# A change to a kernel

A Trainium2 kernel in raw Bass. Each change is traced through the code before it is run; then its result is given, and at the end why.

## The inputs

From the reference program:

~~~python
D_MODEL = 1024
BATCH = 1
SEQ = 512
DEPTH = 2
N_MIXERS = 2
N_RET_LAYERS = (DEPTH + 1) // 2
N_CONV_LAYERS = DEPTH // 2
RET_HEADS = 4
RET_DK = 256
RET_DV = 512
RET_QK = RET_HEADS * RET_DK
RET_V = RET_HEADS * RET_DV
RET_IN = 2 * RET_QK + 2 * RET_V
RET_CHUNK = 128
ROPE_BASE = 10000.0
CONV_WIDTH = 31
MOE_GROUPS = 4
MOE_EXPERTS_PER_GROUP = 8
MOE_EXPERTS = MOE_GROUPS * MOE_EXPERTS_PER_GROUP
MOE_TOPK = 2
MOE_FF = 512
MOE_BLOCK = 128
NORM_EPS = 1e-6
kernel_name = "hybrid_retention_conformer_hmoe"
_drawn_inputs = setup_inputs
def setup_inputs(seed: int = 0) -> dict:
    key = jax.random.key(seed)
    ks = iter(jax.random.split(key, 32))
    D = D_MODEL
    f32 = jnp.float32
    def nrm(shape, scale):
        return jax.random.normal(next(ks), shape, f32) * scale
    x = jax.random.normal(next(ks), (BATCH, SEQ, D), f32)
    offs = jax.random.randint(next(ks), (BATCH, 1), 0, 1024, dtype=jnp.int32)
    positions = (jnp.arange(SEQ, dtype=jnp.int32)[None, :] + offs).astype(jnp.int32)
    return {
        "x": x,
        "positions": positions,
        "norm_mix_g": 1.0 + nrm((DEPTH, D), 0.01),
        "norm_ffn_g": 1.0 + nrm((DEPTH, D), 0.01),
        "ret_w_in": nrm((N_RET_LAYERS, D, RET_IN), D ** -0.5),
        "ret_head_g": 1.0 + nrm((N_RET_LAYERS, RET_V), 0.01),
        "ret_w_out": nrm((N_RET_LAYERS, RET_V, D), RET_V ** -0.5),
        "conv_w_pw1": nrm((N_CONV_LAYERS, D, 2 * D), D ** -0.5),
        "conv_b_pw1": nrm((N_CONV_LAYERS, 2 * D), 0.01),
        "conv_w_dw": nrm((N_CONV_LAYERS, CONV_WIDTH, D), CONV_WIDTH ** -0.5),
        "conv_b_dw": nrm((N_CONV_LAYERS, D), 0.01),
        "conv_ln_g": 1.0 + nrm((N_CONV_LAYERS, D), 0.01),
        "conv_ln_b": nrm((N_CONV_LAYERS, D), 0.01),
        "conv_w_pw2": nrm((N_CONV_LAYERS, D, D), D ** -0.5),
        "conv_b_pw2": nrm((N_CONV_LAYERS, D), 0.01),
        "moe_w_rg": nrm((DEPTH, D, MOE_GROUPS), D ** -0.5),
        "moe_b_rg": nrm((DEPTH, MOE_GROUPS), 0.01),
        "moe_w_re": nrm((DEPTH, D, MOE_EXPERTS), D ** -0.5),
        "moe_b_re": nrm((DEPTH, MOE_EXPERTS), 0.01),
        "moe_w_gate": nrm((DEPTH, MOE_EXPERTS, D, MOE_FF), D ** -0.5),
        "moe_w_up": nrm((DEPTH, MOE_EXPERTS, D, MOE_FF), D ** -0.5),
        "moe_w_down": nrm((DEPTH, MOE_EXPERTS, MOE_FF, D), MOE_FF ** -0.5),
        "final_norm_g": 1.0 + nrm((D,), 0.01),
    }
def setup_inputs(seed=0):
    import zlib
    import numpy as np
    out = dict(_drawn_inputs(seed))
    spreads = {}
    factors = {'ret_head_g': 12.794,
     'conv_b_pw1': 3.908,
     'conv_b_dw': 3.539,
     'conv_ln_g': 33.315,
     'conv_ln_b': 32.31,
     'conv_b_pw2': 21.432,
     'moe_b_rg': 15.118,
     'final_norm_g': 32.057,
     'norm_ffn_g': 5.572,
     'moe_b_re': 4.593}
    for name, (base, spread) in spreads.items():
        noise = np.random.default_rng([zlib.crc32(name.encode()), seed]).standard_normal(out[name].shape)
        drawn = base * np.exp(spread * noise) if base else spread * noise
        out[name] = jnp.asarray(drawn.astype(out[name].dtype))
    for name, factor in factors.items():
        out[name] = (out[name] * factor).astype(out[name].dtype)
    return out
~~~

## The kernel

This version passes the check below. Parts that the changes do not touch are left out, as marked.

~~~python
from contextlib import ExitStack
import numpy as np
import concourse.bass as bass
from concourse import mybir
ALU = mybir.AluOpType
ACT = mybir.ActivationFunctionType
F32 = mybir.dt.float32
F32R = mybir.dt.float32r
I32 = mybir.dt.int32
U32 = mybir.dt.uint32
AX = mybir.AxisListType.X
P = 128
S = 512
D = 1024
NT = S // P
KT = D // P
HEADS, DK, DV = 4, 256, 512
# ... lines 18 to 21 left out
NE = NG * NPG
FF = 512
NL = 2
EPS = 1e-6
BLK = 32
QW = D // 4
GRP = 8
NBLK = 72
BIG = 1.0e6
# ... lines 31 to 36 left out
C_INV, C_QOFF, C_REV4, C_REV32, C_A = 584, 585, 586, 590, 622
C_EYE, NCONST = 630, 662
G_MIX, G_FFN, G_HEAD, B_PW1, B_DW, LN_G, LN_B, W_DW = 0, 16, 32, 48, 64, 72, 80, 88
# ... lines 40 to 49 left out
class Link:
    def __init__(self, eng, sem):
        self.eng, self.sem, self.n = eng, sem, 0
    def sent(self, ins):
        ins.then_inc(self.sem, 1)
        self.n = self.n + 1
    def wait(self):
        self.eng.wait_ge(self.sem, self.n)
    def done(self, ins):
# ... lines 59 to 65 stand in the diff
        def sem(name):
            return ctx.enter_context(nc.semaphore(name))
        def sems(name, n):
            return [sem(f"{name}{i}") for i in range(n)]
        def next_tensor():
            return -(-nc.sbuf_base // 32) * 32
        ps = ctx.enter_context(nc.psum_tensor("ps", [P, 8, 512], F32))
# ... lines 73 to 76 left out
        hT = sb("hT", [P, KT, S])
        area_a_at = next_tensor()
        area_a = sb("area_a", [P, 4096])
        area_b_at = next_tensor()
        area_b = sb("area_b", [P, KT * (S + PAD)])
        area_c_at = next_tensor()
        area_c = sb("area_c", [P, 6144])
        trig_at = next_tensor()
        trig = sb("trig", [P, 2, S])
        const = sb("const", [P, NCONST])
        par = sb("par", [P, NPAR])
        wr = sb("wr", [P, NL, KT, NG + NE])
        bias_2 = sb("bias_2", [P, D])
        bias_r = sb("bias_r", [P, NL, NG + NE])
# ... lines 91 to 99 stand in the diff
        hg = sb("hg", [P, QW])
        hgT = sb("hgT", [P, KT, BLK])
        sg_e = sb("sg_e", [P, P])
        a_e = sb("a_e", [P, P])
        aT_e = sb("aT_e", [P, P])
        def over(name, shape, under, words):
            return nc.alloc_sbuf_tensor_at(name, shape, F32R, offset=under + 4 * words)
# ... lines 107 to 109 left out
        hT_lo = over("hT_lo", [P, KT, S], ring_at, 5 * SLOT)
        oT_hi = over("oT_hi", [P, NT, S], area_a_at, 2048)
        oT_lo = over("oT_lo", [P, NT, S], area_c_at, 2048)
# ... lines 113 to 119 stand in the diff
        ss = small[:, 4:8]
        rt = small[:, 8:12]
        rstd = small[:, 12:16]
        group_exp = small[:, 48:64]
        expert_exp = small[:, 16:20]
# ... lines 125 to 139 left out
        z = area_c[:, 0:4096].rearrange("p (c s) -> p c s", c=KT)
        sig = area_c[:, 4096:5120].rearrange("p (b s) -> p b s", b=2)
        ln_root, ln_scale = sig[:, 0, :], sig[:, 1, :]
# ... lines 143 to 158 stand in the diff
        ranki, blki = room[:, 1816:1824].bitcast(I32), room[:, 1824:1832].bitcast(I32)
# ... lines 160 to 168 stand in the diff
        decay_loaded = sem("decay_loaded")
        par_loaded = sem("par_loaded")
# ... lines 171 to 177 stand in the diff
        root_ready = sem("root_ready")
# ... lines 179 to 185 left out
        combined = sem("combined")
# ... lines 187 to 201 left out
        def both(name):
            return sems(name, NL)
        wts_ready, rstd_ready, logitT_ready, logitT_mm, logit_mm, exp_arg, exp_ready, onehot_ready, rank_mm, cum_ready, spread_ready, idx_mm, idx_ready = (
# ... lines 205 to 217 stand in the diff
            return after_ret[s] + l * (16 * experts + in_conv[s])
# ... lines 219 to 229 left out
        def _(sp):
# ... lines 231 to 233 left out
            sp.dma_start(const[:, :], const_in).then_inc(const_loaded, 16)
# ... lines 235 to 264 left out
            for l in range(NL):
# ... lines 266 to 268 left out
                if l == 0:
                    load_slot(6, w_gu0[l, 2])
                    load_slot(7, w_gu1[l, 2])
# ... lines 272 to 279 stand in the diff
                        s_gu0, s_gu1, s_down = slots_of[n]
                        upto = sp.value_load(cum[0:1, bass.ds(DEPTH * turn + (n - 2), 1)], min_val=1, max_val=NBLK - 1)
# ... lines 282 to 284 left out
                        sp.wait_ge(gu_mm[l], upto)
                        load_slot(s_gu1, gu1_l[bass.ds(e * P, P), :])
                        sp.wait_ge(y_mm[l], upto)
                        load_slot(s_down, down_l[bass.ds(e * P, P), :])
                for e in range(LOOPED, NE):
# ... lines 290 to 293 left out
                    sp.wait_ge(gu_mm[l], upto)
                    load_slot(s_gu1, w_gu1[l, e])
                    sp.wait_ge(y_mm[l], upto)
                    load_slot(s_down, w_down[l, e])
                if l == 0:
                    total = sp.value_load(cum[0:1, NE:NE + 1], min_val=NE, max_val=NBLK - 1)
                    last = sp.value_load(cum[0:1, NE - 1:NE], min_val=1, max_val=NBLK - 1)
                    for j in range(4):
                        if j == 2:
                            sp.wait_ge(y_mm[l], last)
# ... lines 304 to 313 stand in the diff
                        load_slot(n, w_pw2[n])
# ... lines 315 to 334 left out
        def _(pool):
            def split_lo(n, place, s, at):
                pool.wait_ge(hi_ready, n + 1)
                nc.gpsimd.tensor_tensor(w_lo[:, place, :], ring[:, s, at:at + 512],
                                        w_hi[:, place, :].bitcast(F32), ALU.subtract).then_inc(lo_ready, 1)
            with pool.Fori(0, HEADS) as h:
# ... lines 341 to 353 stand in the diff
                            pool.wait_ge(z_ready, 2)
                            nc.gpsimd.tensor_tensor(z_sum, z[:, 0, :], z[:, 1, :], ALU.add).then_inc(z_summed, 1)
                            for c in (2, 3):
                                pool.wait_ge(z_ready, c + 1)
                                pool.wait_ge(z_summed, c - 1)
# ... lines 359 to 389 stand in the diff
            def norm_roots(n, x_ready):
                for i in range(NT):
                    x_ready(i)
                    link.done(nc.scalar.activation(xn[:, i, :], x[:, i, :], ACT.Square, accum_out=ss[:, i:i + 1]))
                    nc.scalar.activation(rt[:, i:i + 1], ss[:, i:i + 1], ACT.Sqrt, bias=eps,
                                         scale=1.0 / D).then_inc(root_ready, 1)
            def split_hi(n, place, s, at):
                act.wait_ge(tile_used, n + 1)
                nc.scalar.copy(w_hi[:, place, :], ring[:, s, at:at + 512]).then_inc(hi_ready, 1)
            def norm_hi(n, m, gain):
                for k in range(KT):
                    act.wait_ge(hT_mm, KT * n + k + 1)
                    nc.scalar.activation(hT_hi[:, k, :], ps[:, k, :], ACT.Copy,
                                         scale=par[:, gain + k:gain + k + 1]).then_inc(hThi_ready, 1)
            def turned_x(n):
                for k in range(0, KT, 2):
                    act.wait_ge(hT_mm, KT * n + k + 1)
                    nc.scalar.copy(hT[:, k, :], ps[:, k, :]).then_inc(hT_even, 1)
# ... lines 408 to 412 left out
            def expert_blocks(l):
                act.wait_ge(exp_arg[l], 1)
                nc.scalar.activation(group_exp, group_exp, ACT.Exp).then_inc(exp_ready[l], 1)
                act.wait_ge(exp_arg[l], 2)
# ... lines 417 to 434 stand in the diff
            for h in range(HEADS):
# ... lines 436 to 441 left out
                if h == 0:
# ... lines 443 to 447 left out
                    link.wait()
                    nc.scalar.activation(x_rt, x_ss, ACT.Sqrt, bias=eps, scale=1.0 / D).then_inc(x_root_ready, 1)
# ... lines 450 to 528 left out
        def _(pe):
# ... lines 530 to 549 left out
            def product(number, bank, weights_stand, operand=None, begin=True, last=True, tiles=range(TILES),
                        split=None, turned=None, done=None):
                tokens = operand or (hT_hi, hT_lo)
                for k in tiles:
# ... lines 554 to 562 left out
                    for m in range(4):
                        cols = slice(m * P, (m + 1) * P)
                        start, stop = begin and k == tiles[0], last and k == tiles[-1]
                        if weights_stand:
                            ins = three(ps[:, bank + m, :], [t[:, cols] for t in w], [t[:, row, :] for t in tokens],
                                        start, stop)
                        else:
                            ins = three(ps[:, bank + m, :], [t[:, row, cols] for t in tokens], w, start, stop)
                        if done is not None and k == tiles[-1] and m < 3:
                            ins.then_inc(done, 1)
                    ins.then_inc(tile_used, 1)
            def pick_rows(l, t):
                pe.wait_ge(rows_known[l], t + 1)
                if not (isinstance(t, int) and t == 0):
# ... lines 577 to 583 stand in the diff
            def turn_block(l, t):
                pe.wait_ge(staged[l], t + 1)
                for c in range(2):
                    last = nc.tensor.transpose(ps[:, 1, c * P:(c + 1) * P], hg[:, c * P:(c + 1) * P], ident)
                last.then_inc(t1_mm[l], 1)
            def route(l):
# ... lines 590 to 607 left out
                for i in range(NT):
# ... lines 609 to 620 stand in the diff
                pe.wait_ge(hgT_ready[l], t + 1)
                for n, (s, done) in enumerate(((s_gu0, gu_half), (s_gu1, gu_mm))):
                    pe.wait_ge(slot_loaded[s], 16 * turn + (expert_base(l, s) + 16))
                    for k in range(KT // 2):
                        for g in range(4):
                            last = nc.tensor.matmul(ps[32 * g:32 * g + 32, 2, 0:256], hgT[:, n * (KT // 2) + k, :],
                                                    gate_up[n][:, k, :, g * P:(g + 1) * P],
# ... lines 628 to 634 stand in the diff
                pe.wait_ge(aT_ready[l], t + 1)
# ... lines 636 to 645 stand in the diff
                        slots = slots_of[n]
                        first = pe.value_load(cum[0:1, bass.ds(DEPTH * turn + n, 1)], min_val=0, max_val=NBLK - 2)
                        after = pe.value_load(cum[0:1, bass.ds(DEPTH * turn + (n + 1), 1)], min_val=1, max_val=NBLK - 1)
                        with pe.Fori(first, after) as t:
                            one_block(l, t, turn, *slots)
                for e in range(LOOPED, NE):
                    first = pe.value_load(cum[0:1, e:e + 1], min_val=0, max_val=NBLK - 2)
# ... lines 653 to 658 stand in the diff
                pe.wait_ge(x_loaded[i], 16)
# ... lines 660 to 700 left out
                                turned=(4 * h if n == 0 else None))
# ... lines 702 to 707 stand in the diff
                    pe.wait_ge(u_ready, 2 * j - 2)
# ... lines 709 to 711 left out
            for m in range(ROUNDS):
                pe.wait_ge(u_ready, (6, 8)[m])
                for n in range(WIDTH - HELD[m]):
                    if n == 0 or n == DIAGS:
                        pe.wait_ge(diag_ready, KT if n == 0 else KT + 4)
                    for c in range(4):
                        for r in range(4):
                            rows, cols = square(r, c)
# ... lines 720 to 723 left out
                for c in range(4):
                    for r in range(4):
                        rows, cols = square(r, c)
                        last = nc.tensor.matmul(ps[cols, 4 * m + r, :], const[rows, C_EYE:C_EYE + BLK],
                                                held[m][rows, c, :], start=False, stop=True,
                                                tile_position=(32 * r, 32 * c))
# ... lines 730 to 748 left out
        def _(dve):
# ... lines 750 to 774 left out
            def first_max(l, scores, best, rev, n, oh, ready=None):
# ... lines 776 to 779 left out
                ins = V.tensor_tensor(oh, eq[:, :, 0:n], pick[:, :].unsqueeze(2).to_broadcast(shape), ALU.is_equal)
# ... lines 781 to 784 left out
            def know_rows(l, t):
                first = isinstance(t, int) and t == 0
                if not first:
                    dve.wait_ge(rows_known[l], t)
                    dve.wait_ge(pick_mm[l], t)
                dve.wait_ge(hot_step[l], 2 * t + 1)
                V.tensor_tensor(both_hot[:, :, :], const[:, C_MOD:C_MOD + BLK].unsqueeze(1).to_broadcast([P, 8, BLK]),
                                pos[:, :].unsqueeze(2).to_broadcast([P, 8, BLK]), ALU.is_equal) \
                    .then_inc(hot_step[l], 1)
                dve.wait_ge(hot_step[l], 2 * t + 2)
                V.tensor_tensor(block_rows[:, :, :], both_hot[:, 0:NT, :], both_hot[:, NT:2 * NT, :], ALU.add) \
                    .then_inc(rows_known[l], 1)
                V.tensor_scalar(pos[:, :], pos[:, :], -float(BLK), None, ALU.add).then_inc(hot_step[l], 1)
            def turned_block(l, t, gain):
                dve.wait_ge(t1_mm[l], t + 1)
                for c in range(2):
                    ins = V.tensor_tensor(
                        hgT[:, :, :].rearrange("p (q c) s -> p c q s", c=2)[:, c],
                        ps[:, 1, c * P:(c + 1) * P].rearrange("p (q s) -> p q s", q=4),
                        par[:, gain:gain + KT].rearrange("p (q c) -> p c q", c=2)[:, c].unsqueeze(2)
                        .to_broadcast([P, 4, BLK]), ALU.mult)
                ins.then_inc(hgT_ready[l], 1)
            def stage(l, t):
# ... lines 808 to 814 stand in the diff
                dve.wait_ge(logit_mm[l], 1)
# ... lines 816 to 820 left out
                link.wait()
# ... lines 822 to 833 left out
                link.wait()
# ... lines 835 to 840 left out
                link.done(V.scalar_tensor_tensor(out=le[:, :, :], in0=oh[:, 0:NT, :], scalar=-3.0 * FAR,
                                                 in1=le[:, :, :], op0=ALU.mult, op1=ALU.add))
# ... lines 843 to 848 stand in the diff
                link.done(V.tensor_scalar(blocks[:, :], count[:, :], 1.0, None, ALU.max))
                link.done(V.tensor_tensor_scan(upto[:, :], blocks[:, :], blocks[:, :], 0.0, ALU.add, ALU.bypass))
# ... lines 851 to 860 left out
                V.scalar_tensor_tensor(out=pos[:, :], in0=base[:, :], scalar=float(BLK), in1=rank[:, :],
                                       op0=ALU.mult, op1=ALU.add).then_inc(hot_step[l], 1)
                know_rows(l, 0)
                link.done(V.tensor_copy(ranki[:, :], rank[:, :]))
                link.done(V.tensor_single_scalar(blki[:, :], ranki[:, :], 5, ALU.arith_shift_right))
# ... lines 866 to 918 stand in the diff
            V.memset(small[:, 0:4], EPS).then_inc(pad_zero, 1)
            link.done(V.memset(cum[:, 0:1], 0))
            dve.wait_ge(par_loaded, 16)
            norm_lo(0, 0, G_MIX)
            V.sem_inc(x_added, 8)
# ... lines 924 to 948 left out
            with dve.Fori(0, HEADS // 2) as pair:
                for odd in range(2):
# ... lines 951 to 969 left out
                    for i in range(NT):
# ... lines 971 to 974 left out
                        V.scalar_tensor_tensor(out=sg[:, i, :], in0=ps[:, B + i, :], scalar=rstd[:, i:i + 1],
                                               in1=sg[:, i, :], op0=ALU.mult, op1=ALU.mult).then_inc(on_ready, 1)
# ... lines 977 to 982 left out
                    for m in range(8):
# ... lines 984 to 986 left out
                        V.tensor_tensor(x[:, i, n * 512:(n + 1) * 512], x[:, i, n * 512:(n + 1) * 512], ps[:, (A if n else B) + i, :],
                                        ALU.add).then_inc(x_added, 1)
            dve.wait_ge(x_added, 8 * HEADS + 8)
# ... lines 990 to 997 stand in the diff
            link.sent(V.memset(uT[:, :, 0:PAD], 0.0))
            for n, lot in ((0, range(KT)), (DIAGS, range(4, KT))):
                for c in lot:
# ... lines 1001 to 1003 left out
                    V.tensor_tensor(dst, const[:, C_EYE:C_EYE + BLK].unsqueeze(1).to_broadcast([P, many, BLK]),
                                    par[:, at:at + many].unsqueeze(2).to_broadcast([P, many, BLK]),
                                    ALU.mult).then_inc(diag_ready, 1)
            link.wait()
            def glu(j):
                for c in (2 * j, 2 * j + 1):
                    dve.wait_ge(sig_ready, c + 1)
                    V.scalar_tensor_tensor(out=uT[:, c, PAD:PAD + S], in0=ps[:, 4 * (j % 2) + c % 2, :],
                                           scalar=par[:, B_PW1 + c:B_PW1 + c + 1], in1=sig[:, c % 2, :],
                                           op0=ALU.add, op1=ALU.mult).then_inc(u_ready, 1)
            glu(0)
            taps = steps = 0
            for m in range(ROUNDS):
                for pair in range(2):
# ... lines 1018 to 1020 left out
                    for k in range(HELD[m]):
                        for c in (2 * pair, 2 * pair + 1):
                            steps = steps + 1
# ... lines 1024 to 1054 left out
            def scale_z(k):
                V.tensor_tensor(z[:, k, :], z[:, k, :], ln_scale, ALU.mult).then_inc(zn_ready, 1)
# ... lines 1057 to 1064 left out
            for n in range(2):
                for i in range(NT):
# ... lines 1067 to 1070 left out
                    V.tensor_tensor(x[:, i, n * 512:(n + 1) * 512], x[:, i, n * 512:(n + 1) * 512],
                                    ps[:, 4 * n + i, :], ALU.add).then_inc(x2_added, 1)
# ... lines 1073 to 1083 stand in the diff
    c[:, C_ID:C_ID + P] = np.eye(P)
    c[:, C_TRI:C_TRI + P] = p[:, None] < p[None, :]
# ... lines 1086 to 1090 left out
    c[:, C_EYE:C_EYE + BLK] = p[:, None] % BLK == np.arange(BLK)[None, :]
    c[:, C_REV4:C_REV4 + NG] = NG - np.arange(NG)
# ... lines 1093 to 1099 stand in the diff
        decay[h] = np.where(gap >= 0, (1.0 - 2.0 ** (-5.0 - h)) ** np.maximum(gap, 0), 0.0) * DK ** -0.5
    return c, decay.astype(np.float32)
def kernel(**inputs):
# ... lines 1103 to 1105 left out
    const, decay = shape_constants()
# ... lines 1107 to 1115 left out
    def slots(w):
        n = w.shape[1]
        return w.reshape(KT, P, n, 512).transpose(2, 1, 0, 3).reshape(n, P, SLOT)
    def tiled(w):
        rows, cols = w.shape[2:]
# ... lines 1121 to 1124 left out
    arrays = {
# ... lines 1126 to 1129 left out
        "w_out": a["ret_w_out"][0].reshape(HEADS, 4, P, D).transpose(0, 2, 1, 3).reshape(HEADS, P, SLOT),
        "w_pw1": slots(a["conv_w_pw1"][0].reshape(D, 2, 4, 2 * P).transpose(0, 2, 1, 3).reshape(D, 4, 4 * P)),
# ... lines 1132 to 1138 stand in the diff
    aps = [nc.dram_tensor(n, arrays[n].shape, mybir.dt.from_np(arrays[n].dtype), kind="ExternalInput").ap()
# ... lines 1140 to 1144 left out
~~~

## The check

Each version is built for the chip and then run in the instruction-level simulator with its race detector on. The run must end, and the outputs must be finite and agree with the reference within bounds. A version can fail by a data race, a semaphore race, a deadlock, NaN or inf, wrong values, a read of memory that it has not written, or a refusal by the build. The simulator fills memory that was never written with NaN and refuses most reads of bytes that still belong to an earlier tile.

## Change 1, to the kernel above

~~~diff
--- before.py
+++ after.py
@@ -59,7 +59,7 @@
         self.sent(ins)
         self.wait()
 def program(nc, x_in, pos_in, const_in, decay_in, par_in, w_qk, w_v, w_g, w_out, w_pw1, w_pw2, b_pw2,
-            w_router, b_router, w_gu0, w_gu1, w_down, g_final, out):
+            w_router, b_router, w_gu0, w_gu1, w_down, g_final, tok_in, out):
     with ExitStack() as ctx:
         def sb(name, shape, dt=F32):
             return ctx.enter_context(nc.sbuf_tensor(name, shape, dt))
@@ -91,9 +91,11 @@
         small = sb("small", [P, 64])
         counting = sb("counting", [P, 2, P], F32R)
         cum = sb("cum", [P, NE + 2], I32)
-        idx = sb("idx", [P, NBLK], I32)
-        idx_s = sb("idx_s", [P, GRP], I32)
-        wts = sb("wts", [P, 2, NT])
+        slots = sb("slots", [P, 2 * NBLK])
+        slot_now = sb("slot_now", [P, 1])
+        coef = sb("coef", [P, 3, 8])
+        wts_hi = sb("wts_hi", [P, 8], F32R)
+        wts = sb("wts", [P, 8])
         pos = sb("pos", [P, 2 * NT])
         both_hot = sb("both_hot", [P, 2 * NT, BLK])
         block_rows = sb("block_rows", [P, NT, BLK])
@@ -113,7 +115,10 @@
         route_at = 4096
         onehot_r = over("onehot_r", [P, (NT * 2 + 1) * NE], area_c_at, route_at + 1152)
         slot_hot_r = over("slot_hot_r", [P, 8, P], trig_at, 0)
-        block_hot_r = over("block_hot_r", [P, 8, NBLK], area_c_at, route_at)
+        block_hot_r = over("block_hot_r", [P, 3, 8, NBLK], area_c_at, route_at)
+        y_hi = over("y_hi", [P, QW], area_c_at, route_at)
+        y_lo = over("y_lo", [P, QW], area_c_at, route_at + QW)
+        slot_tok = over("slot_tok", [P, S], area_c_at, route_at + 2 * QW)
         ident = const[:, C_ID:C_ID + P]
         ones = const[:, C_ONE:C_ONE + P]
         eps = small[:, 0:1]
@@ -143,16 +148,13 @@
         z_sum = area_c[:, 5120:5632]
         held = [z[:, 4:8, :], ring[:, 2, 0:2048].rearrange("p (c s) -> p c s", c=4)]
         z_squares = area_a[:, :].rearrange("p (c s) -> p c s", c=KT)
-        ytile = [area_a[:, 0:2048], area_a[:, 2048:4096],
-                 hT[:, 0:4, :].rearrange("p k s -> p (k s)"), hT[:, 4:8, :].rearrange("p k s -> p (k s)")]
-        room = area_c[:, route_at:route_at + GRP * QW]
+        room = area_c[:, route_at:route_at + 2048]
         logitsT = area_c[0:NG + NE, route_at:route_at + S]
         logits = room[:, 512:656].rearrange("p (i e) -> p i e", i=NT)
         le = room[:, 656:784].rearrange("p (i e) -> p i e", i=NT)
         eq = room[:, 784:912].rearrange("p (i e) -> p i e", i=NT)
-        block_hot = room[:, 576:1152].rearrange("p (j b) -> p j b", j=8)
-        work = room[:, 1440:1696].rearrange("p (j e) -> p j e", j=8)
-        table = room[:, 1696:1696 + NBLK]
+        block_hot = room[:, 1152:1728].rearrange("p (j b) -> p j b", j=8)
+        work = room[:, 0:256].rearrange("p (j e) -> p j e", j=8)
         group_hot = room[:, 1768:1784].rearrange("p (i g) -> p i g", i=NT)
         pick, best, second, gate = (room[:, 1784 + 4 * n:1788 + 4 * n] for n in range(4))
         rank, base = room[:, 1800:1808], room[:, 1808:1816]
@@ -160,9 +162,8 @@
         count, blocks, upto = room[:, 1832:1864].bitcast(I32), room[:, 1864:1896], room[:, 1896:1928]
         places = [ring[:, n, :] for n in range(NSLOT)] + \
             [area_c[:, 0:SLOT], area_b[:, 0:SLOT], hT[:, :, :].rearrange("p k s -> p (k s)")]
-        gfin = trig[:, :, :].rearrange("p a s -> p (a s)")
-        y_out = area_c[:, 4096:4096 + GRP * QW].rearrange("p (b c) -> p b c", b=GRP)
-        y_dram = [nc.dram_tensor(f"y_dram{l}", [8 * S, QW], F32, kind="Internal").ap() for l in range(NL)]
+        gfin = bias_2[:, :]
+        tok_number = trig[:, 0, :]
         slot_loaded = sems("slot_loaded", 3 * DEPTH)
         x_loaded = sems("x_loaded", NT)
         const_loaded = sem("const_loaded")
@@ -171,7 +172,6 @@
         router_loaded = sem("router_loaded")
         pos_loaded = sem("pos_loaded")
         gfin_loaded = sem("gfin_loaded")
-        y_loaded = [sems(f"y_loaded{l}_", NT) for l in range(NL)]
         out_stored = sem("out_stored")
         dve_link = sem("dve_link")
         act_link = sem("act_link")
@@ -205,13 +205,11 @@
             both(n) for n in ("wts_ready", "rstd_ready", "logitT_ready", "logitT_mm", "logit_mm", "exp_arg", "exp_ready", "onehot_ready", "rank_mm", "cum_ready",
                               "spread_ready", "idx_mm", "idx_ready"))
         hot_step, rows_known, pick_mm, staged = (both(n) for n in ("hot_step", "rows_known", "pick_mm", "staged"))
-        scattered_lo, scattered_hi, y_free, rows_out = (
-            both(n) for n in ("scattered_lo", "scattered_hi", "y_free", "rows_out"))
+        tok_loaded, slot_known, tok_hot, y_split, y_rounded, first_mm, second_mm, added = (
+            both(n) for n in ("tok_loaded", "slot_known", "tok_hot", "y_split", "y_rounded", "first_mm", "second_mm", "added"))
         gu_half = both("gu_half")
-        idx_copied, t1_mm, hgT_ready, gu_mm, silu_ready, act_ready, t2_mm, aT_ready, \
-            y_mm, y_ready = (
-                both(n) for n in ("idx_copied", "t1_mm", "hgT_ready", "gu_mm",
-                                  "silu_ready", "act_ready", "t2_mm", "aT_ready", "y_mm", "y_ready"))
+        t1_mm, hgT_ready, gu_mm, silu_ready, act_ready, t2_mm, aT_ready, y_mm = (
+            both(n) for n in ("t1_mm", "hgT_ready", "gu_mm", "silu_ready", "act_ready", "t2_mm", "aT_ready", "y_mm"))
         after_ret = [64, 64, 64, 64, 0, 0, 0, 0, 0]
         def expert_base(l, s):
             experts = len(range(s // 3, NE, DEPTH))
@@ -272,8 +270,9 @@
                 sp.wait_ge(logitT_mm[l], 1)
                 load_slot(8, w_down[l, 2])
                 sp.wait_ge(cum_ready[l], 1)
+                sp.wait_ge(idx_mm[l], 1)
+                sp.dma_start(tok_number, tok_in.partition_broadcast(P)).then_inc(tok_loaded[l], 16)
                 if l == 1:
-                    sp.wait_ge(idx_mm[l], 1)
                     sp.dma_start(gfin, g_final.partition_broadcast(P)).then_inc(gfin_loaded, 16)
                 with sp.Fori(1, LOOPED // DEPTH) as turn:
                     for n in range(DEPTH):
@@ -304,10 +303,6 @@
                         else:
                             sp.wait_ge(gu_mm[l], last if j < 2 else total)
                         load_slot(j, w_pw1[j])
-                sp.wait_ge(rows_out[l], 1)
-                for i in range(NT):
-                    sp.dma_start(ytile[i], y_dram[l].rearrange("(t r) c -> t (r c)", r=8)[i * P:(i + 1) * P, :]) \
-                        .then_inc(y_loaded[l][i], 16)
                 if l == 0:
                     for n in range(2):
                         sp.wait_ge(lo_ready, ret_tiles + (n + 1) * TILES)
@@ -341,13 +336,7 @@
                 for s in range(4):
                     for k in range(TILES):
                         split_lo(4 * TILES * h + (s * TILES + k), k % NWT, s, tile_column(s == 3, k))
-            scatter_bound = pool.to_reg(8 * S - 1)
             for l in range(NL):
-                def scatter(b):
-                    pool.indirect_dma_start(
-                        y_dram[l], bass.IndirectOffsetOnAxis(ap=idx_s[:, b:b + 1].bitcast(U32), axis=0),
-                        y_out[:, b, :], None, bounds_check=scatter_bound, oob_is_err=False) \
-                        .then_inc((scattered_lo if b < GRP // 2 else scattered_hi)[l], 16)
                 if l == 1:
                     for n in range(pw1_tiles + 2 * TILES):
                         if n == pw1_tiles + NWT:
@@ -359,31 +348,15 @@
                                 nc.gpsimd.tensor_tensor(z_sum, z_sum, z[:, c, :], ALU.add).then_inc(z_summed, 1)
                         split_lo(ret_tiles + n, n % NWT, n // TILES % 4, tile_column(False, n % TILES))
                 pool.wait_ge(idx_ready[l], 1)
-                pool.sem_inc(y_free[l], GRP)
-                total = pool.value_load(cum[0:1, NE:NE + 1], min_val=NE, max_val=NBLK - GRP)
-                steps = pool.value_load(cum[0:1, NE + 1:NE + 2], min_val=NE // GRP - 1, max_val=NBLK // GRP - 2)
-                with pool.Fori(0, steps) as g:
-                    pool.tensor_copy(idx_s[:, :], idx[:, bass.ds(GRP * g, GRP)]).then_inc(idx_copied[l], 1)
-                    pool.wait_ge(idx_copied[l], g + 1)
-                    for b in range(GRP):
-                        pool.wait_ge(y_ready[l], GRP * g + (b + 1))
-                        pool.nop(nofuse=True)
-                        scatter(b)
-                        if b == GRP - 2:
-                            pool.wait_ge(scattered_lo[l], 8 * GRP * g + 8 * GRP)
-                            pool.sem_inc(y_free[l], GRP // 2)
-                    pool.wait_ge(scattered_hi[l], 8 * GRP * g + 8 * GRP)
-                    pool.sem_inc(y_free[l], GRP // 2)
-                pool.tensor_copy(idx_s[:, :], idx[:, bass.ds(GRP * steps, GRP)]).then_inc(idx_copied[l], 1)
-                pool.wait_ge(idx_copied[l], steps + 1)
-                for b in range(GRP):
-                    pool.wait_ge(y_ready[l], GRP * steps + (b + 1))
+                pool.wait_ge(tok_loaded[l], 16)
+                total = pool.value_load(cum[0:1, NE:NE + 1], min_val=NE, max_val=NBLK - 1)
+                with pool.Fori(0, total) as t:
+                    pool.tensor_copy(slot_now[:, :], slots[:, bass.ds(t, 1)]).then_inc(slot_known[l], 1)
+                    pool.wait_ge(slot_known[l], t + 1)
+                    pool.wait_ge(second_mm[l], t + 1)
                     pool.nop(nofuse=True)
-                    scatter(b)
-                pool.wait_ge(scattered_lo[l], 8 * GRP * steps + 8 * GRP)
-                pool.wait_ge(scattered_hi[l], 8 * GRP * steps + 8 * GRP)
-                pool.wait_ge(pick_mm[l], total + 2)
-                pool.sem_inc(rows_out[l], 1)
+                    nc.gpsimd.tensor_scalar(slot_tok[:, :], tok_number, slot_now[:, 0:1], None,
+                                            ALU.is_equal).then_inc(tok_hot[l], 1)
         @block.scalar
         def _(act):
             link = Link(act, act_link)
@@ -417,18 +390,16 @@
                 nc.scalar.activation(expert_exp, expert_exp, ACT.Exp).then_inc(exp_ready[l], 1)
                 act.wait_ge(cum_ready[l], 1)
                 total = act.value_load(cum[0:1, NE:NE + 1], min_val=NE, max_val=NBLK - 1)
-                act.wait_ge(wts_ready[l], 1)
+                act.wait_ge(idx_ready[l], 1)
                 with act.Fori(0, total) as t:
                     act.wait_ge(gu_mm[l], t + 1)
                     nc.scalar.activation(sg_e[:, :], ps[:, 2, 0:P], ACT.Silu).then_inc(silu_ready[l], 1)
                     act.wait_ge(t2_mm[l], t + 1)
                     nc.scalar.copy(aT_e[:, :], ps[:, 3, 0:P]).then_inc(aT_ready[l], 1)
                     act.wait_ge(y_mm[l], t + 1)
-                    act.wait_ge(y_free[l], t + 1)
-                    nc.scalar.copy(area_c[:, bass.ds((t % GRP) * QW + 4096, QW)], ps[:, 4, 0:QW]) \
-                        .then_inc(y_ready[l], 1)
-                act.wait_ge(y_ready[l], total)
-                act.sem_inc(y_ready[l], GRP)
+                    act.wait_ge(second_mm[l], t + 1)
+                    nc.scalar.activation(y_hi[:, :], ps[:, 3, P:P + QW], ACT.Copy,
+                                         scale=slots[:, bass.ds(t + NBLK, 1)]).then_inc(y_rounded[l], 1)
             act.dma_start(par[:, :], par_in).then_inc(par_loaded, 16)
             act.wait_ge(par_loaded, 16)
             norm_hi(0, 0, G_MIX)
@@ -577,7 +548,7 @@
                     pe.wait_ge(staged[l], t)
                 for i in range(NT):
                     for g in range(4):
-                        last = nc.tensor.matmul(ps[32 * g:32 * g + 32, 6, 0:QW], block_rows[:, i, :],
+                        last = nc.tensor.matmul(ps[32 * g:32 * g + 32, 0, 0:QW], block_rows[:, i, :],
                                                 xn[:, i, g * QW:(g + 1) * QW],
                                                 start=(i == 0), stop=(i == NT - 1), tile_position=(0, 32 * g))
                 last.then_inc(pick_mm[l], 1)
@@ -609,12 +580,21 @@
                     pe.wait_ge(xn_ready, 4 * (2 * l) + i + 1)
                 pick_rows(l, 0)
                 turn_block(l, 0)
-                pick_rows(l, 1)
                 pe.wait_ge(spread_ready[l], 1)
                 for j in range(8):
-                    last = nc.tensor.matmul(ps[:, 7, 0:NBLK], slot_hot_r[:, j, :], block_hot_r[:, j, :],
-                                            start=(j == 0), stop=(j == 7))
+                    last = nc.tensor.matmul(ps[:, 7, 0:3 * NBLK].rearrange("p (q b) -> p q b", q=3), slot_hot_r[:, j, :],
+                                            block_hot_r[:, :, j, :], start=(j == 0), stop=(j == 7))
                 last.then_inc(idx_mm[l], 1)
+            def put_rows(half, bank, done):
+                for i in range(2):
+                    cols = slice((2 * half + i) * P, (2 * half + i + 1) * P)
+                    for n, part in enumerate((y_hi, y_lo)):
+                        for g in range(4):
+                            rows = slice(32 * g, 32 * g + 32)
+                            last = nc.tensor.matmul(ps[:, bank + g, i * QW:(i + 1) * QW], slot_tok[rows, cols],
+                                                    part[rows, :], start=(i == 0 and n == 0), stop=(i == 1 and n == 1),
+                                                    tile_position=(32 * g, 0))
+                last.then_inc(done, 1)
             def one_block(l, t, turn, s_gu0, s_gu1, s_down):
                 gate_up = [places[s].rearrange("p (k w f) -> p k w f", k=KT // 2, w=2) for s in (s_gu0, s_gu1)]
                 down = places[s_down].rearrange("p (k d) -> p k d", k=4)
@@ -628,7 +608,11 @@
                                                     start=(n == 0 and k == 0), stop=(n == 1 and k == KT // 2 - 1),
                                                     tile_position=(0, 32 * g))
                     last.then_inc(done[l], 1)
-                pick_rows(l, t + 2)
+                pe.wait_ge(y_split[l], t + 1)
+                pe.wait_ge(tok_hot[l], t + 1)
+                pe.wait_ge(added[l], 4 * t + 4)
+                put_rows(0, 4, first_mm[l])
+                pick_rows(l, t + 1)
                 pe.wait_ge(act_ready[l], t + 1)
                 nc.tensor.transpose(ps[:, 3, 0:P], a_e[:, :], ident).then_inc(t2_mm[l], 1)
                 turn_block(l, t + 1)
@@ -636,10 +620,12 @@
                 pe.wait_ge(slot_loaded[s_down], 16 * turn + (expert_base(l, s_down) + 16))
                 for k in range(4):
                     for g in range(4):
-                        last = nc.tensor.matmul(ps[32 * g:32 * g + 32, 4, 0:256], aT_e[:, k * BLK:(k + 1) * BLK],
+                        last = nc.tensor.matmul(ps[32 * g:32 * g + 32, 3, P:P + QW], aT_e[:, k * BLK:(k + 1) * BLK],
                                                 down[:, k, g * 256:(g + 1) * 256],
                                                 start=(k == 0), stop=(k == 3), tile_position=(0, 32 * g))
                 last.then_inc(y_mm[l], 1)
+                pe.wait_ge(added[l], 4 * t + 6)
+                put_rows(1, 4, second_mm[l])
             def experts(l):
                 with pe.Fori(0, LOOPED // DEPTH) as turn:
                     for n in range(DEPTH):
@@ -653,6 +639,12 @@
                     after = pe.value_load(cum[0:1, e + 1:e + 2], min_val=1, max_val=NBLK - 1)
                     with pe.Fori(first, after) as t:
                         one_block(l, t, e // DEPTH, *slots_of[e % DEPTH])
+                total = pe.value_load(cum[0:1, NE:NE + 1], min_val=NE, max_val=NBLK - 1)
+                pe.wait_ge(y_split[l], total + 1)
+                pe.wait_ge(tok_hot[l], total + 1)
+                pe.wait_ge(added[l], 4 * total + 4)
+                put_rows(0, 4, first_mm[l])
+                put_rows(1, 0, second_mm[l])
             pe.sem_inc(tile_used, NWT)
             pe.wait_ge(const_loaded, 16)
             for i in range(NT):
@@ -702,6 +694,7 @@
             turn_x(x_added, 8 * HEADS + 8)
             route(0)
             experts(0)
+            pe.wait_ge(combined, NT)
             turn_norm(2)
             for j in range(4):
                 if j >= 2:
@@ -808,7 +801,7 @@
                 if not (isinstance(t, int) and t == 0):
                     dve.wait_ge(t1_mm[l], t)
                 dve.wait_ge(pick_mm[l], t + 1)
-                V.tensor_copy(hg[:, :], ps[:, 6, 0:QW]).then_inc(staged[l], 1)
+                V.tensor_copy(hg[:, :], ps[:, 0, 0:QW]).then_inc(staged[l], 1)
             def route(l, gain):
                 dve.wait_ge(logitT_mm[l], 1)
                 V.tensor_copy(logitsT, ps[0:NG + NE, 0, :]).then_inc(logitT_ready[l], 1)
@@ -843,6 +836,17 @@
                 link.done(V.tensor_reduce(second[:, :], le[:, :, :], AX, ALU.max))
                 V.tensor_tensor(expert_exp, second[:, :], best[:, :], ALU.subtract).then_inc(exp_arg[l], 1)
                 first_max(l, le[:, :, :], second[:, :], rev, NE, oh_r[:, NT:2 * NT, :], onehot_ready[l])
+                dve.wait_ge(exp_ready[l], 2)
+                link.done(V.tensor_reduce(gate[:, :], group_exp.rearrange("p (i g) -> p i g", i=NT), AX, ALU.add))
+                link.done(V.reciprocal(gate[:, :], gate[:, :]))
+                link.done(V.tensor_scalar(second[:, :], expert_exp, 1.0, None, ALU.add))
+                link.done(V.reciprocal(second[:, :], second[:, :]))
+                link.done(V.tensor_tensor(wts[:, 0:NT], second[:, :], gate[:, :], ALU.mult))
+                link.done(V.tensor_tensor(wts[:, NT:2 * NT], wts[:, 0:NT], expert_exp, ALU.mult))
+                link.done(V.tensor_copy(wts_hi[:, :], wts[:, :]))
+                link.sent(V.tensor_copy(coef[:, 1, :], wts_hi[:, :].bitcast(F32)))
+                link.sent(V.tensor_tensor(coef[:, 2, :], wts[:, :], wts_hi[:, :].bitcast(F32), ALU.subtract))
+                link.done(V.tensor_copy(coef[:, 0, :], const[:, C_A:C_A + 8]))
                 dve.wait_ge(rank_mm[l], 1)
                 link.done(V.tensor_scalar(count[:, :], ps[:, 5, 8 * NE:9 * NE], BLK - 1.0, None, ALU.add))
                 link.done(V.tensor_single_scalar(count[:, :], count[:, :], 5, ALU.arith_shift_right))
@@ -866,53 +870,61 @@
                 link.done(V.tensor_single_scalar(ranki[:, :], ranki[:, :], BLK - 1, ALU.bitwise_and))
                 link.done(V.tensor_copy(rank[:, :], ranki[:, :]))
                 link.done(V.tensor_tensor(base[:, :], base[:, :], blki[:, :], ALU.add))
-                link.sent(V.tensor_tensor(block_hot[:, :, :],
+                link.done(V.tensor_tensor(block_hot[:, :, :],
                                           const[:, C_IOTA:C_IOTA + NBLK].unsqueeze(1).to_broadcast([P, 8, NBLK]),
                                           base[:, :].unsqueeze(2).to_broadcast([P, 8, NBLK]), ALU.is_equal))
-                stage(l, 0)
-                know_rows(l, 1)
-                turned_block(l, 0, gain)
                 link.sent(V.tensor_tensor(slot_hot_r[:, :, :],
                                           const[:, C_MOD:C_MOD + P].unsqueeze(1).to_broadcast([P, 8, P]),
                                           rank[:, :].unsqueeze(2).to_broadcast([P, 8, P]), ALU.is_equal))
-                link.wait()
-                V.tensor_tensor(block_hot_r[:, :, :], block_hot[:, :, :],
-                                const[:, C_A:C_A + 8].unsqueeze(2).to_broadcast([P, 8, NBLK]), ALU.mult) \
+                stage(l, 0)
+                link.sent(V.tensor_tensor(block_hot_r[:, 0], block_hot[:, :, :],
+                                          coef[:, 0, :].unsqueeze(2).to_broadcast([P, 8, NBLK]), ALU.mult))
+                turned_block(l, 0, gain)
+                link.done(V.tensor_tensor(block_hot_r[:, 1], block_hot[:, :, :],
+                                          coef[:, 1, :].unsqueeze(2).to_broadcast([P, 8, NBLK]), ALU.mult))
+                V.tensor_tensor(block_hot_r[:, 2], block_hot[:, :, :],
+                                coef[:, 2, :].unsqueeze(2).to_broadcast([P, 8, NBLK]), ALU.mult) \
                     .then_inc(spread_ready[l], 1)
-                stage(l, 1)
-                know_rows(l, 2)
+                know_rows(l, 1)
                 dve.wait_ge(idx_mm[l], 1)
-                link.done(V.tensor_scalar(table, ps[:, 7, 0:NBLK], 0.0, BIG, ALU.is_equal, ALU.mult))
-                link.done(V.tensor_tensor(table, table, ps[:, 7, 0:NBLK], ALU.add))
-                V.tensor_scalar(idx[:, :], table, 4.0, const[:, C_QOFF:C_QOFF + 1],
-                                ALU.mult, ALU.add).then_inc(idx_ready[l], 1)
-                dve.wait_ge(exp_ready[l], 2)
-                link.done(V.tensor_reduce(gate[:, :], group_exp.rearrange("p (i g) -> p i g", i=NT), AX, ALU.add))
-                link.done(V.reciprocal(gate[:, :], gate[:, :]))
-                link.done(V.tensor_scalar(second[:, :], expert_exp, 1.0, None, ALU.add))
-                link.done(V.reciprocal(second[:, :], second[:, :]))
-                link.done(V.tensor_tensor(wts[:, 0, :], second[:, :], gate[:, :], ALU.mult))
-                V.tensor_tensor(wts[:, 1, :], wts[:, 0, :], expert_exp, ALU.mult).then_inc(wts_ready[l], 1)
-            def expert_blocks(l, gain):
+                link.done(V.tensor_copy(slots[:, NBLK:2 * NBLK], ps[:, 7, 2 * NBLK:3 * NBLK]))
+                link.sent(V.tensor_tensor(slots[:, NBLK:2 * NBLK], slots[:, NBLK:2 * NBLK], ps[:, 7, NBLK:2 * NBLK],
+                                          ALU.add))
+                link.done(V.tensor_copy(slots[:, 0:NBLK], ps[:, 7, 0:NBLK]))
+                V.sem_inc(idx_ready[l], 1)
+                link.sent(V.tensor_scalar(y_hi[:, :], const[:, 0:QW], 0.0, None, ALU.mult))
+                link.sent(V.tensor_scalar(y_lo[:, :], const[:, 0:QW], 0.0, None, ALU.mult))
+                link.done(V.tensor_scalar(slot_tok[:, :], const[:, 0:S], 0.0, None, ALU.mult))
+                V.sem_inc(y_split[l], 1)
+                V.sem_inc(tok_hot[l], 1)
+                V.sem_inc(added[l], 4)
+            def add_tile(i, bank):
+                return V.tensor_tensor(x[:, i, :].rearrange("p (g c) -> p g c", g=4),
+                                       x[:, i, :].rearrange("p (g c) -> p g c", g=4),
+                                       ps[:, bank:bank + 4, i % 2 * QW:(i % 2 + 1) * QW], ALU.add)
+            def expert_blocks(l, gain, n):
                 total = dve.value_load(cum[0:1, NE:NE + 1], min_val=NE, max_val=NBLK - 1)
                 with dve.Fori(0, total) as t:
                     dve.wait_ge(silu_ready[l], t + 1)
                     V.tensor_tensor(a_e[:, :], sg_e[:, :], ps[:, 2, P:2 * P], ALU.mult).then_inc(act_ready[l], 1)
-                    dve.wait_ge(gu_mm[l], t + 1)
+                    dve.wait_ge(first_mm[l], t + 1)
+                    add_tile(0, 4).then_inc(added[l], 1)
+                    stage(l, t + 1)
+                    add_tile(1, 4).then_inc(added[l], 1)
                     turned_block(l, t + 1, gain)
-                    stage(l, t + 2)
-                    know_rows(l, t + 3)
-            def combine(l, n):
-                dve.wait_ge(wts_ready[l], 1)
-                for i in range(NT):
-                    dve.wait_ge(y_loaded[l][i], 16)
-                    for k in range(2):
-                        ins = V.scalar_tensor_tensor(out=x[:, i, :], in0=ytile[i][:, k * D:(k + 1) * D],
-                                                     scalar=wts[:, k, i:i + 1], in1=x[:, i, :],
-                                                     op0=ALU.mult, op1=ALU.add)
-                        if k == 0:
-                            link.done(ins)
-                    ins.then_inc(combined, 1)
+                    know_rows(l, t + 2)
+                    dve.wait_ge(y_rounded[l], t + 1)
+                    V.scalar_tensor_tensor(out=y_lo[:, :], in0=ps[:, 3, P:P + QW],
+                                           scalar=slots[:, bass.ds(t + NBLK, 1)], in1=y_hi[:, :].bitcast(F32),
+                                           op0=ALU.mult, op1=ALU.subtract).then_inc(y_split[l], 1)
+                    dve.wait_ge(second_mm[l], t + 1)
+                    add_tile(2, 4).then_inc(added[l], 1)
+                    add_tile(3, 4).then_inc(added[l], 1)
+                for i in range(NT):
+                    if i % 2 == 0:
+                        dve.wait_ge(second_mm[l] if i else first_mm[l], total + 1)
+                    dve.wait_ge(added[l], 4 * total + (i + 1))
+                    add_tile(i, 0 if i > 1 else 4).then_inc(combined, 1)
                     if i > 0:
                         scale_norm(n, [i - 1])
                 scale_norm(n, [NT - 1])
@@ -990,8 +1002,7 @@
             turned_x(1)
             expert_norm(0, 1)
             route(0, G_FFN)
-            expert_blocks(0, G_FFN)
-            combine(0, 2)
+            expert_blocks(0, G_FFN, 2)
             norm_lo(2, 1, G_MIX + KT)
             for i in range(NT):
                 link.sent(V.tensor_tensor(x[:, i, :], x[:, i, :], bias_2[:, :], ALU.add))
@@ -1073,11 +1084,10 @@
             turned_x(3)
             expert_norm(1, 3)
             route(1, G_FFN + KT)
-            expert_blocks(1, G_FFN + KT)
             dve.wait_ge(gfin_loaded, 16)
-            combine(1, 4)
+            expert_blocks(1, G_FFN + KT, 4)
 _NAMES = ("x_in", "pos_in", "const_in", "decay_in", "par_in", "w_qk", "w_v", "w_g", "w_out", "w_pw1", "w_pw2", "b_pw2",
-          "w_router", "b_router", "w_gu0", "w_gu1", "w_down", "g_final")
+          "w_router", "b_router", "w_gu0", "w_gu1", "w_down", "g_final", "tok_in")
 def shape_constants():
     c = np.zeros((P, NCONST), np.float32)
     p = np.arange(P)
@@ -1093,7 +1103,7 @@
     c[:, C_REV32:C_REV32 + NE] = NE - np.arange(NE)
     for j in range(8):
         tok = (j % NT) * P + p
-        c[:, C_A + j] = 2 * tok + j // NT + 1
+        c[:, C_A + j] = tok + 1
     gap = np.arange(S)[None, :] - p[:, None]
     decay = np.zeros((HEADS, P, S), np.float64)
     for h in range(HEADS):
@@ -1132,7 +1142,7 @@
         "w_pw2": slots(crossed(a["conv_w_pw2"][0]).reshape(D, 2, 512)), "b_pw2": a["conv_b_pw2"], "w_router": router.transpose(2, 0, 1, 3),
         "b_router": np.concatenate([a["moe_b_rg"], a["moe_b_re"]], axis=1).reshape(1, NL * (NG + NE)),
         "w_gu0": gate_up[:, :, :, 0], "w_gu1": gate_up[:, :, :, 1], "w_down": tiled(a["moe_w_down"]),
-        "g_final": a["final_norm_g"].reshape(1, D),
+        "g_final": a["final_norm_g"].reshape(1, D), "tok_in": np.arange(1, S + 1, dtype=np.float32).reshape(1, S),
     }
     arrays = {k: np.ascontiguousarray(v) for k, v in arrays.items()}
     nc = bacc.Bacc("TRN2", target_bir_lowering=False, num_devices=1)
~~~

### Trace

1. The diff in order.
 - Signature, `_NAMES` and arrays gain `tok_in` [1, 512], values 1..512.
 - `idx`, `idx_s` and the old `wts` go. `slots` [P,144], `slot_now`, `coef`, `wts_hi` and `wts` [P,8] arrive.
 - In area_c, `block_hot_r` grows to [P,3,8,72], `y_hi`/`y_lo`/`slot_tok` are overlaid, and `block_hot` and `work` move.
 - `gfin` moves to `bias_2`, and `tok_number` takes `trig[:, 0, :]`.
 - `ytile`, `y_dram` and their semaphores go. `tok_loaded`, `slot_known`, `tok_hot`, `y_split`, `y_rounded`, `first_mm`, `second_mm` and `added` arrive.
 - SP loads `tok_number`. Pool builds `slot_tok` instead of scattering. ACT writes `y_hi`.
 - PE picks into bank 0, puts y in bank 3 columns 128..383, and `put_rows` fills banks 4-7, or 0-3 at the end.
 - DVE computes weights earlier and adds into x inside the loop. `combine` becomes the tail of `expert_blocks`.
 - PE waits `combined` before `turn_norm(2)`.

2. Overlay in words of area_c. `block_hot_r` covers 4096..5823, parts starting at 4096, 4672 and 5248. `onehot_r` is 5248..5535, and `block_hot`, `room[:, 1152:1728]`, is 5248..5823. So part 2 lies exactly on `block_hot`. Does writing part 2 destroy an input still needed? Part 0 is sent, part 1 is `link.done`, and part 2 comes last, element on the same element. Nothing reads `block_hot` later. The overwrite of `onehot_r` follows `dve.wait_ge(rank_mm[l], 1)` and the ranks. `rank` starts at 5896, beyond 5823. `work` at 4096..4351 lies on `logitsT`, whose PE reader finished at `logit_mm`. Room for all of it: 4096+2048 = 6144, the tensor's width.

3. `y_hi` 4096..4351, `y_lo` 4352..4607 and `slot_tok` 4608..5119 are zeroed after `dve.wait_ge(idx_mm[l], 1)`, when PE has read `block_hot_r`. Zeroing uses `const` times 0.0, finite data, and ends with `link.done` before `y_split`, `tok_hot` and `added` are raised. The first `put_rows` therefore adds real zeros. No NaN source here.

4. Index matmul: 3*72 = 216 fp32 columns, one bank. Its start at j=0 covers all 216 columns. Copies go PSUM to SBUF, then SBUF plus PSUM: one PSUM tensor per instruction, which is legal. An empty slot gives token 0 against `tok_in` from 1, so no column matches. Weights are hi plus lo, and the j order (first choices in 0..3, second in 4..7) matches `oh_r` and `C_A`.

5. Counts, trip t=0. `added` starts 4, `y_split` 1, `tok_hot` 1. PE waits y_split 1, tok_hot 1, added 4, puts half 0 (first_mm 1), and `pick_rows(1)` needs rows_known 2 (given by `know_rows(0)` and `(1)`) and staged 1. DVE: silu 1, first_mm 1, add tile 0 (added 5), stage(1) needs pick_mm 2, add tile 1 (added 6), turned_block(1) needs t1_mm 2, know_rows(2) needs pick_mm 2, then waits y_rounded 1. PE reaches y, waits added 6, puts half 1 (second_mm 1). ACT then writes `y_hi`, y_rounded 1. DVE writes `y_lo` (y_split 2), then tiles 2 and 3 (added 8). Pool's `slot_tok` comes after second_mm 1 (tok_hot 2). Trip t=1 waits 2, 2, 8. No cycle.

6. Middle and last. At t=10 PE wants y_split 11, tok_hot 11, added 44, and all are reached after ten trips. After the loop with total=40: y_split 41, tok_hot 41, added 164 = 4+160. The tail waits added 161..164, exactly tile i's last add. first_mm and second_mm reach 41. Good.

7. Semaphore race on `tok_hot`, raised by DVE and Pool? Pool's first increment needs second_mm 1, which follows PE's wait for 1. The two increments are ordered.

8. PSUM. Bank 3 holds aT in 0..127 and y in 128..383. Could PE's next transpose meet the ACT or DVE read of y? It follows `pe.wait_ge(y_split[l], t + 1)`, raised after the DVE read, which followed ACT's. The y matmuls follow `aT_ready`. The y start clears bits of the transpose, not data, as the Trainium skill's PSUM page says. Closed.

9. Bank 0. `pick_rows(l, 0)` has no staged wait; is the router's logitT still being read there? It waits rows_known 1, which DVE raises after the whole ranking. Later picks wait staged. Banks 4-7: put half 0 waits for all earlier adds, half 1 for tiles 0 and 1. Bank 7's table reads precede y_split 1.

10. `put_rows` uses four row tiles. The PSUM page forbids different row tiles in one bank at once; g writes bank+g, so each tile owns a bank. Per bank, start occurs at i=0, n=0 and clears the 2 KiB bank; columns 256..511 then find clear bits and are overwritten at i=1, n=0, and n=1 adds. Right sums.

11. Final `put_rows(1, 0)` fills banks 0-3 after the loop. Bank 0 was staged before `turn_block(total)`. Bank 1's read in `turned_block(l, total)` precedes the last y_split on DVE, a FIFO engine. Bank 2's reads precede act_ready. Bank 3's precede y_split. DVE's tail reads tiles 0,1 from 4-7 and 2,3 from 0-3, matching. `combined` NT guards the next turn.

12. Removed `dve.wait_ge(gu_mm[l], t + 1)`: hgT is rewritten only after t1_mm t+2, issued behind those matmuls. x read-after-write on DVE: tile 0 at t+1 waits first_mm t+2, behind PE's added 4t+8. Pool's next `slot_now` copy follows its reader on the same Q7 core's own partitions.

13. `trig`: the load waits idx_mm, after `slot_hot_r` is read; layer 1's `slot_hot_r` follows the layer 0 adds, hence Pool's last read. `bias_2` is overwritten after idx_mm[1], after its use. The local `slots = slots_of[n]` in PE's `experts` shadows only there. `wts_ready` loses its increment, and its printed waits are gone too.

14. `scale=slots[:, bass.ds(t + NBLK, 1)]` and the DVE scalar use a register offset in a pointer scalar. Pool copies to `slot_now` first, ACT and DVE do not. The Trainium skill does not say whether such an offset is refused; no printed line shows a fault. The added SBUF is about 97 words per partition, small.

15. The orderings close on every printed path. The riskiest new access is PE's next write to bank 3 beside the y reads, closed by `pe.wait_ge(y_split[l], t + 1)`. The residual doubt is the dynamic pointer scalar. A pass is forecast.

Verdict before the run: it passes the check (chance of passing: 77 in 100).

### Result

The version failed with a data race.

~~~text
RaceCondition: Single-core race (core 0)
WRITE(slot_now) without proper synchronization with prior op READ(slot_now) which is Pool instruction #139, but this WRITE is only synchronized with Pool instructions through #137.
Prior Instruction I-599 :  PL TensorScalarPtr out=[dt.float32r@slot_tok_60_set:[[512, 128], [1, 512]]] in=[dt.float32@trig_set:[[1024, 128], [1, 512]], dt.float32@slot_now_set:[[1, 128], [1, 1]]] op0=AluOpType.is_equal reverse0=False op1=AluOpType.bypass reverse1=False apply_transpose=False is_tensor_scalar_addr=False is_scalar_tensor_tensor=False is_tensor_tensor_scan=False negate_second_output=False  update:S[tok_hot0]++1
Current Instruction I-589 :  PL TensorCopy out=[dt.float32@slot_now_set:[[1, 128], [1, 1]]] in=[dt.float32@slots_set:R[Pool_tmp_592][[144, 128], [1, 1]]]  update:S[slot_known0]++1
~~~

## Trying a fix

The message sets Pool's `tensor_copy` into `slot_now` (I-589) against the earlier `tensor_scalar` that reads `slot_now[:, 0:1]` (I-599, Pool instruction #139); the copy is covered only through #137. The change's new loop waits `slot_known[l]` between copy and reader, but nothing between that reader and the next trip's copy. The copy of trip t+1 comes first in its trip, before `pool.wait_ge(second_mm[l], t + 1)`. Step 12 leaned on program order and on each core owning its partitions, which gives the check no completion to count. A repair must wait for the reader. It raises `tok_hot[l]`: DVE's opening 1 plus t from earlier trips makes t+1 before trip t's copy. A wait on `second_mm` would also follow PE's use, which is more than the copy needs. No other printed reader is left so.

~~~diff
--- before.py
+++ after.py
@@ -352,4 +352,5 @@
                 total = pool.value_load(cum[0:1, NE:NE + 1], min_val=NE, max_val=NBLK - 1)
                 with pool.Fori(0, total) as t:
+                    pool.wait_ge(tok_hot[l], t + 1)
                     pool.tensor_copy(slot_now[:, :], slots[:, bass.ds(t, 1)]).then_inc(slot_known[l], 1)
                     pool.wait_ge(slot_known[l], t + 1)
~~~

Trip 0 waits for DVE's increment, which needs nothing from Pool's loop; trip t waits for Pool's own t increments besides, so no cycle arises. Layer 1's count starts afresh, and DVE raises it only after layer 0's last `second_mm`, behind the last reader. No tensor or increment is added. The remaining risk is a fault that this early stop hid, in the final trips, the bank 0 to 3 tail or layer 1; the printed orders there close. Chance of passing: 80 in 100.

The patched version passed the check.

The run confirms that the wait on `tok_hot[l]` closes the race and that the counts close without deadlock; the patched version was not run on a chip. The patch removes the race that the check reported with a real completion wait. It gives up the overlap of the next `slot_now` copy with the running `tensor_scalar`. The pass also shows that the build accepts the dynamic pointer scalars which step 14 doubted.

## Why change 1 failed

The deciding rule comes from the message: for this check, Pool program order alone does not order a write after a read. Before the change, `pool.wait_ge(scattered_lo[l], ...)` and `pool.wait_ge(scattered_hi[l], ...)` held the next `idx_s` copy behind its readers.

The GPSIMD page is narrower. It says that a core starts its next instruction once it has finished its share, and warns of bytes that a different core wrote. Both operands span all partitions from the same start, so each core reads and rewrites its own. By that page only the checker objects; this was not run on a chip.

The trace in hindsight. Step 12 met the exact pair and closed it wrongly: "Pool's next `slot_now` copy follows its reader on the same Q7 core's own partitions." It took a statement about the chip's cores as enough for a check that includes a race detector, and named no wait.

The same loop hints at the rule: `pool.wait_ge(slot_known[l], t + 1)` guards the copy against its reader on that same engine and those same partitions. A partner wait for the opposite direction was missing, and the patched version supplies it.

Step 5 ran the counts of two trips but followed only the waits that exist, so it could show that there is no deadlock, yet not this race. Step 15's "The orderings close on every printed path" is false for this check: the printed Pool loop held the open pair. It then named bank 3 as the riskiest access and the dynamic pointer scalar as the residual doubt, and left Pool out. The recounted numbers hold: 97 added words, 216 columns, `added` at 164 for a total of 40.

To carry over. When a change adds a one-buffer copy and its reader to a Pool loop, look for a wait that covers the reader's completion before the next trip's copy, because this check's race detector does not accept Pool program order for that write after read.
